# A change to a kernel

A Trainium2 kernel in Tile for eight cores. Each change is traced through the code before it is run; then its result is given, and at the end why.

## The inputs

From the reference program:

~~~python
D_MODEL = 1024
BATCH = 1
SEQ = 1024
DEPTH = 2
CHUNK = 64
N_A = max(1, DEPTH // 2)
N_B = DEPTH - N_A
GDN_HEADS = 8
GDN_HEAD_DIM = 128
GDN_WIDTH = GDN_HEADS * GDN_HEAD_DIM
CONV_WIDTH = 4
SB_HEADS = 16
SB_HEAD_DIM = 64
SB_WIDTH = SB_HEADS * SB_HEAD_DIM
Q_BLOCK = 128
EPS = 1e-6
kernel_name = "yoco_gdn_stickbreaking_trunk"
_drawn_inputs = setup_float32
def setup_float32(seed: int = 0) -> dict:
    key = jax.random.key(0)
    ks = jax.random.split(key, 24)
    D = D_MODEL
    nrm = lambda k, shape, s: jax.random.normal(k, shape, jnp.float32) * s
    dt = jnp.exp(jax.random.uniform(ks[8], (N_A, GDN_HEADS), minval=np.log(1e-3), maxval=np.log(1e-1)))
    return {
        "x": nrm(ks[0], (BATCH, SEQ, D), 1.0),
        "c": nrm(ks[1], (BATCH, D), 1.0),
        "norm_g": 1.0 + nrm(ks[2], (DEPTH, D), 0.02),
        "w_ada": nrm(ks[3], (DEPTH, D, 3 * D), 0.5 * D ** -0.5),
        "b_ada": nrm(ks[4], (DEPTH, 3 * D), 0.02),
        "w_in_a": nrm(ks[5], (N_A, D, 4 * GDN_WIDTH + 2 * GDN_HEADS), D ** -0.5),
        "conv_w_a": nrm(ks[6], (N_A, CONV_WIDTH, 3 * GDN_WIDTH), CONV_WIDTH ** -0.5),
        "a_log_a": jnp.log(jax.random.uniform(ks[7], (N_A, GDN_HEADS), minval=1.0, maxval=16.0)),
        "dt_bias_a": dt + jnp.log(-jnp.expm1(-dt)),
        "o_gain_a": 1.0 + nrm(ks[9], (N_A, GDN_HEAD_DIM), 0.02),
        "w_out_a": nrm(ks[10], (N_A, GDN_WIDTH, D), GDN_WIDTH ** -0.5),
        "kv_norm_g": 1.0 + nrm(ks[11], (D,), 0.02),
        "w_ada_kv": nrm(ks[12], (D, 2 * D), 0.5 * D ** -0.5),
        "b_ada_kv": nrm(ks[13], (2 * D,), 0.02),
        "w_kv": nrm(ks[14], (D, 2 * SB_WIDTH), D ** -0.5),
        "k_gain": 1.0 + nrm(ks[15], (SB_HEAD_DIM,), 0.02),
        "w_in_b": nrm(ks[16], (N_B, D, 2 * SB_WIDTH), D ** -0.5),
        "q_gain_b": 1.0 + nrm(ks[17], (N_B, SB_HEAD_DIM), 0.02),
        "w_out_b": nrm(ks[18], (N_B, SB_WIDTH, D), SB_WIDTH ** -0.5),
    }
def setup_float32(seed=0):
    import zlib
    import numpy as np
    out = dict(_drawn_inputs(seed))
    spreads = {}
    factors = {'norm_g': 7.725,
     'b_ada': 2.929,
     'o_gain_a': 8.0,
     'kv_norm_g': 8.0,
     'b_ada_kv': 8.0,
     'k_gain': 8.0,
     'q_gain_b': 8.0}
    for name, (base, spread) in spreads.items():
        noise = np.random.default_rng([zlib.crc32(name.encode()), seed]).standard_normal(out[name].shape)
        drawn = base * np.exp(spread * noise) if base else spread * noise
        out[name] = __import__('jax').numpy.asarray(drawn.astype(out[name].dtype))
    for name, factor in factors.items():
        out[name] = (out[name] * factor).astype(out[name].dtype)
    return out
def setup_inputs():
    return {k: jnp.asarray(v).astype(jnp.bfloat16) for k, v in setup_float32(0).items()}
~~~

## The kernel

This version passes the check below.

~~~python
from concourse import mybir
import concourse.bass as bass
ACT = mybir.ActivationFunctionType
OP = mybir.AluOpType
AX = mybir.AxisListType
ET_ = mybir.EngineType
BF = mybir.dt.bfloat16
HF = mybir.dt.float16
F32 = mybir.dt.float32
G8 = [list(range(8))]
AXES = ("core_a", "core_b", "hbm")
def input_shard_spec():
    return {
        "w_ada": (None, None, AXES),
        "w_ada_kv": (None, AXES),
        "a_log_a": (None, AXES),
        "dt_bias_a": (None, AXES),
    }
def kernel(tc, ins, outs):
    nc = tc.nc
    with tc.manual_schedule(engines={ET_.PE, ET_.SP}):
        body(tc, nc, ins, outs)
def run_interleaved(main, fill, n=1):
    for _ in main:
        for _ in range(n):
            next(fill, None)
    for _ in fill:
        pass
def body(tc, nc, ins, outs):
    V, S, P, T, Y = nc.vector, nc.scalar, nc.gpsimd, nc.tensor, nc.sync
    out = outs[0]
    pools = {}
    def open_pool(name, **kw):
        cm = tc.sbuf_pool(name=name, **kw)
        pools[name] = cm
        return cm.__enter__()
    def close_pool(name):
        pools.pop(name).__exit__(None, None, None)
    sb = open_pool("sb", bufs=1)
    wk = open_pool("wk", bufs=2)
    pp_cm = tc.psum_pool(name="ps", bufs=8)
    pp = pp_cm.__enter__()
    pa = open_pool("pa", bufs=1)
    def bank(dt=F32, n=None):
        return pp.tile([128, n or (512 if dt == F32 else 1024)], dt, name="b", tag="b")
    def t_(shape, dt, name, tag=None, pool=None, at=None):
        if at is None:
            return (pool or sb).tile(shape, dt, name=name, tag=tag or name)
        return pa.tile(shape, dt, name=name, tag=tag or name, offset=at)
    def flat(ap):
        return ap.rearrange("p a b -> p (a b)")
    def after(ins_, dep, reason):
        tc.add_manual_dep(ins_.ins, dep.ins.name, mybir.DependencyInfo(mybir.DependencyClass.Sync, mybir.DependencyReason.DATA), reason=reason)
    O_X = 0
    O_H = O_X + 16384
    O_W = O_H + 16384
    O_A0 = O_W + 8256
    O_PRE = O_A0 + 6144
    O_ACT = O_PRE + 6336
    O_DG = O_ACT + 6144
    O_ET = O_DG + 3072
    O_M1 = O_ET + 4096
    O_STG = O_M1 + 10240
    O_G0 = O_STG + 6144
    O_TH = O_G0 + 2048
    x = ins["x"]
    def rows(ap):
        return ap.rearrange("(a b) -> a b", b=128)
    start = tc.manual_schedule(engines={ET_.PE, ET_.SP, ET_.Pool, ET_.DVE, ET_.Activation})
    start.__enter__()
    RC = t_([8, 128], BF, "RC", at=O_PRE + 4096)
    Y.dma_start(out=RC[:], in_=rows(ins["c"][0, :]))
    wada_src = ins["w_ada"].rearrange("l (k p) c -> p k l c", p=128)
    wada0 = t_([128, 8, 384], BF, "wada0", at=O_A0)
    Y.dma_start(out=wada0[:], in_=wada_src[:, :, 0, :])
    R0 = t_([32, 128], BF, "R0", at=O_PRE + 4352)
    Y.dma_start(out=R0[0:24, :], in_=rows(ins["b_ada"][0, :]))
    Y.dma_start(out=R0[24:32, :], in_=rows(ins["norm_g"][0, :]))
    pid = Y.partition_id()
    xown = t_([128, 1024], BF, "xown")
    Y.dma_start(out=xown[:], in_=x[0, bass.ds(pid * 128, 128), :])
    xt = [t_([128, 1024], BF, f"x{i}", at=O_X + 2048 * i) for i in range(8)]
    def load_x(i):
        return Y.dma_start(out=xt[i][:], in_=x[0, 128 * i : 128 * i + 128, :])
    for i in range(4):
        load_x(i)
    zer = t_([128, 512], BF, "zer", at=O_PRE + 2048 * 3)
    V.memset(zer[:], 0.0)
    def warm(n, w=512, src=None):
        wb = bank()
        z = zer if src is None else src
        for _ in range(n):
            T.matmul(wb[:, 0:w], lhsT=z[:, 0:128], rhs=z[:, 0:w], start=True, stop=True)
    mod0 = t_([128, 8, 4], F32, "mod0")
    cc0 = tc.collective(replica_groups=G8, shared_outs=[mod0[:]], sems=1)
    cc = cc0.__enter__()
    warm(6)
    idn = t_([128, 128], BF, "idn")
    P.memset(idn[:], 0.0)
    P.affine_select(out=idn[:], in_=idn[:], pattern=[[-1, 128]], compare_op=OP.not_equal, fill=1.0, base=0, channel_multiplier=1)
    idh = t_([128, 128], HF, "idh")
    V.tensor_copy(idh[:], idn[:])
    mhalf = t_([128, 16], F32, "mhalf")
    P.memset(mhalf[:], -0.5)
    ones = t_([128, 128], BF, "ones")
    P.memset(ones[:], 1.0)
    U = t_([128, 128], BF, "U")
    P.affine_select(out=U[:], in_=ones[:], pattern=[[1, 128]], compare_op=OP.is_ge, fill=0.0, base=0, channel_multiplier=-1)
    NU = t_([128, 128], BF, "NU")
    P.tensor_scalar(NU[:], U[:], -1.0, None, OP.mult)
    SU = t_([128, 128], HF, "SU")
    P.affine_select(out=SU[:], in_=ones[:], pattern=[[1, 128]], compare_op=OP.is_ge, fill=0.0, base=-1, channel_multiplier=-1)
    z1 = wk.tile([128, 128], BF, name="dgt", tag="dgt", bufs=4)
    P.memset(z1[:], 0.0)
    mpos = t_([128, 128], BF, "mpos")
    P.affine_select(out=mpos[:], in_=z1[:], pattern=[[1, 128]], compare_op=OP.is_ge, fill=1e30, base=0, channel_multiplier=-1)
    mkeep = t_([128, 128], BF, "mkeep")
    P.affine_select(out=mkeep[:], in_=z1[:], pattern=[[-1, 128]], compare_op=OP.is_ge, fill=-1e9, base=-1, channel_multiplier=1)
    masks = {}
    def make_mask(b_):
        m = wk.tile([128, 64], HF, name="mw", tag="mw")
        n2 = 64 // b_
        P.memset(m[:], 1.0)
        mv = m[:].rearrange("p (g j) -> p g j", j=b_)
        P.affine_select(out=mv, in_=mv, pattern=[[-2 * b_, n2], [0, b_]], compare_op=OP.is_ge, fill=0.0, base=-b_, channel_multiplier=1)
        P.affine_select(out=mv, in_=mv, pattern=[[2 * b_, n2], [0, b_]], compare_op=OP.is_ge, fill=0.0, base=2 * b_ - 1, channel_multiplier=-1)
        m4 = t_([128, 256], HF, f"mm{b_}")
        P.tensor_copy(m4[:].rearrange("p (a b) -> p a b", a=4), m[:].unsqueeze(1).to_broadcast([128, 4, 64]))
        masks[b_] = m4
    rc = bank(BF)
    T.transpose(rc[:, 0:8], RC[:], idn[0:8, 0:8])
    thc = t_([128, 8], F32, "thc")
    S.activation(thc[:], rc[:, 0:8], ACT.Tanh, scale=0.5)
    ca = t_([128, 8], HF, "ca")
    V.scalar_tensor_tensor(ca[:], thc[:], 1.0, rc[:, 0:8], OP.add, OP.mult)
    warm(8)
    mp = bank()
    for j in range(3):
        for k in range(8):
            T.matmul(mp[:, j : j + 1], lhsT=wada0[:, k, 128 * j : 128 * j + 128], rhs=ca[:, k : k + 1], start=(k == 0), stop=(k == 7))
    LV = (1, 2, 4, 8, 16, 32, 64)
    ev = t_([128, 7], F32, "ev")
    for l, b_ in enumerate(LV):
        V.reduce_sum(ev[:, l : l + 1], idn[:].rearrange("p (g h j) -> p g h j", h=2, j=b_)[:, :, 0, :], AX.XY)
    Ys = [t_([128, 4, 128], HF, f"Y{h}") for h in range(2)]
    for h in range(2):
        V.memset(Ys[h][:], 0.0)
    dt32 = t_([128, 2], F32, "dt32")
    xs = [t_([128, 1024], HF, f"xs{i}", at=O_STG + 2048 * i if i < 3 else O_M1 + 2048 * (i - 3)) for i in range(8)]
    def rsqrt_(o, i_, scale):
        n = i_.shape[1]
        P.tensor_scalar(o, i_, scale, 1e-6, OP.mult, OP.add)
        P.tensor_tensor(o, o, mhalf[:, 0:n], OP.pow)
    mod0s = t_([128, 4], F32, "mod0s")
    ssx = t_([128, 3], F32, "ssx")
    jx = [t_([128, 512], BF, f"jx{i}", at=O_PRE + 1024 * i) for i in range(2)]
    S.activation(jx[0][:], xown[:, 0:512], ACT.Square, accum_out=ssx[:, 0:1])
    V.scalar_tensor_tensor(jx[1][:], xown[:, 512:1024], 1.0, xown[:, 512:1024], OP.mult, OP.mult, accum_out=ssx[:, 1:2])
    rs_op = P.tensor_tensor(ssx[:, 2:3], ssx[:, 0:1], ssx[:, 1:2], OP.add)
    rsqrt_(mod0s[:, 3:4], ssx[:, 2:3], 1.0 / 1024)
    V.tensor_scalar(mod0s[:, 0:3], mp[:, 0:3], 0.5, None, OP.mult)
    (r,) = cc.sems
    cc.remote_dma_broadcast_einops(mod0[:], mod0s[:], remote_sem=r, repeat="R p f -> S p R f")
    cc.wait_inc(r, 16, acquire=[mod0[:]])
    cc0.__exit__(None, None, None)
    trig0 = cc.last_trigger
    def behind(d, dep=None):
        after(d, trig0 if dep is None else dep, "behind a send")
    for i in range(4, 8):
        behind(load_x(i), rs_op)
    wz = t_([128, 8, 130], BF, "wz", at=O_W)
    wq3 = [t_([128, 8, 128], BF, f"wq{q}", at=O_W + 2112 + 2048 * q) for q in range(3)]
    wina = ins["w_in_a"][0, :, :].rearrange("(k p) c -> p k c", p=128)
    RCW = t_([12, 128], BF, "RCW")
    cw = ins["conv_w_a"][0, :, :]
    for qi in (1, 0, 2):
        behind(Y.dma_start(out=RCW[4 * qi : 4 * qi + 4, :], in_=cw[:, bass.ds(pid * 128 + 1024 * qi, 128)]))
    dtf = t_([128, 2], BF, "sc2")
    behind(Y.dma_start(out=dtf[:, 0:1], in_=ins["a_log_a"][0:1, 0:1].to_broadcast([128, 1])))
    behind(Y.dma_start(out=dtf[:, 1:2], in_=ins["dt_bias_a"][0:1, 0:1].to_broadcast([128, 1])))
    for j in range(2):
        behind(Y.dma_start(out=wz[:, :, 128 + j : 129 + j], in_=wina[:, :, bass.ds(pid + 4096 + 8 * j, 1)]))
    behind(Y.dma_start(out=wz[:, :, 0:128], in_=wina[:, :, bass.ds(pid * 128 + 3072, 128)]))
    for q in (1, 0, 2):
        behind(Y.dma_start(out=wq3[q][:], in_=wina[:, :, bass.ds(pid * 128 + 1024 * q, 128)]))
    rp0 = bank(BF)
    T.transpose(rp0[:, 0:32], R0[:], idn[0:32, 0:32])
    RT0 = t_([128, 32], F32, "RT0")
    V.tensor_copy(RT0[:], rp0[:, 0:32])
    warm(4)
    rsx = mod0[:, :, 3]
    m0 = t_([128, 24], F32, "m0")
    sc0 = t_([128, 8], F32, "sc0")
    def scale_x(i, eng):
        if eng is S:
            S.activation(xs[i][:], xt[i][:], ACT.Copy, scale=mod0[:, i, 3:4])
            return
        eng.tensor_scalar(xs[i][:], xt[i][:], mod0[:, i, 3:4], None, OP.mult)
    for b_ in LV:
        make_mask(b_)
    scale_x(0, V)
    scale_x(1, S)
    scale_x(2, V)
    V.tensor_tensor(m0[:].rearrange("p (r j) -> p r j", j=3), mod0[:, :, 0:3], RT0[:, 0:24].rearrange("p (r j) -> p r j", j=3), OP.add)
    V.scalar_tensor_tensor(sc0[:], m0[:, 8:16], 1.0, RT0[:, 24:32], OP.add, OP.mult)
    scale_x(4, V)
    scale_x(3, S)
    hT = [[t_([128, 512], HF, f"hT{k}_{hh}", at=O_H + 8192 * hh + 1024 * k) for k in range(8)] for hh in range(2)]
    def trans_x(hh):
        bs = [bank(HF) for _ in range(4)]
        for i in range(4):
            for k in range(8):
                c0 = 512 * (k % 2) + 128 * i
                T.transpose(bs[k // 2][:, c0 : c0 + 128], xs[4 * hh + i][:, 128 * k : 128 * k + 128], idh[:])
            if hh == 0:
                warm(1)
        return bs
    def evac_x(hh, b, g, eng):
        for k in (2 * g, 2 * g + 1):
            src = b[:, 512 * (k % 2) : 512 * (k % 2) + 512]
            if eng is S:
                S.activation(hT[hh][k][:], src, ACT.Identity, scale=sc0[:, k : k + 1], bias=m0[:, k : k + 1])
            else:
                V.tensor_scalar(hT[hh][k][:], src, sc0[:, k : k + 1], m0[:, k : k + 1], OP.mult, OP.add)
    bx0 = trans_x(0)
    evac_x(0, bx0[0], 0, S)
    evac_x(0, bx0[1], 1, S)
    evac_x(0, bx0[2], 2, V)
    scale_x(5, V)
    evac_x(0, bx0[3], 3, V)
    scale_x(6, V)
    scale_x(7, V)
    bx1 = trans_x(1)
    rpc = bank(BF)
    T.transpose(rpc[:, 0:12], RCW[:], idn[0:12, 0:12])
    RTC = t_([128, 12], F32, "RTC")
    V.tensor_copy(RTC[:], rpc[:, 0:12])
    V.tensor_copy(dt32[:], dtf[:])
    ea = t_([128, 1], F32, "ea")
    S.activation(ea[:], dt32[:, 0:1], ACT.Exp)
    evac_x(1, bx1[0], 0, V)
    evac_x(1, bx1[3], 3, S)
    evac_x(1, bx1[1], 1, V)
    evac_x(1, bx1[2], 2, V)
    R = t_([64, 128], BF, "R")
    P.memset(R[:], 0.0)
    behind(Y.dma_start(out=R[0:24, :], in_=rows(ins["b_ada"][1, :])))
    behind(Y.dma_start(out=R[24:40, :], in_=rows(ins["b_ada_kv"])))
    behind(Y.dma_start(out=R[40:48, :], in_=rows(ins["norm_g"][1, :])))
    behind(Y.dma_start(out=R[48:56, :], in_=rows(ins["kv_norm_g"])))
    for j in range(2):
        behind(Y.dma_start(out=R[56:57, 64 * j : 64 * j + 64], in_=ins["k_gain"].rearrange("(o a) -> o a", o=1)))
        behind(Y.dma_start(out=R[57:58, 64 * j : 64 * j + 64], in_=ins["q_gain_b"][0:1, :]))
    behind(Y.dma_start(out=R[58:59, :], in_=ins["o_gain_a"][0:1, :]))
    wada1 = t_([128, 8, 384], BF, "wada1", at=O_M1)
    behind(Y.dma_start(out=wada1[:], in_=wada_src[:, :, 1, :]))
    wadk = t_([128, 8, 256], BF, "wadk", at=O_M1 + 6144)
    behind(Y.dma_start(out=wadk[:], in_=ins["w_ada_kv"].rearrange("(k p) c -> p k c", p=128)))
    dcv = [t_([128, 4, 128], HF, f"dcv{q}", at=O_DG + 1024 * q) for q in range(3)]
    def taps(q):
        for j in range(4):
            P.tensor_scalar(dcv[q][:, j, :], idn[:], RTC[:, 4 * q + j : 4 * q + j + 1], None, OP.mult)
    taps(1)
    gates = [t_([128, 1024], HF, "gate0", at=O_G0), t_([128, 1024], HF, "gate1", at=O_ET)]
    def gate_gen(gi, mm, eng):
        for hh in range(2):
            b = bank()
            for i in range(4):
                k = 4 * hh + i
                dgt = wk.tile([128, 128], HF, name="dgt", tag="dgt", bufs=4)
                eng.tensor_scalar(dgt[:], idn[:], mm[:, 16 + k : 17 + k], None, OP.mult)
                T.matmul(b[:, 128 * i : 128 * i + 128], lhsT=ones[:], rhs=dgt[:], start=True, stop=True)
            S.copy(gates[gi][:, 512 * hh : 512 * hh + 512], b[:])
            yield
    Xs, XTs = [], []
    for h in range(2):
        for nm, l in (("X", Xs), ("XT", XTs)):
            t = t_([128, 4, 128], HF, f"{nm}s{h}", at=O_X + 12288 + 2048 * (nm == "X") + 1024 * h)
            V.tensor_copy(t[:], idh[:].unsqueeze(1).to_broadcast([128, 4, 128]))
            l.append(t)
    pre = [[t_([128, 515], HF, f"pre{qi}_{hh}", at=O_PRE + 1056 * (3 * hh + qi)) for qi in range(3)] for hh in range(2)]
    act = [[t_([128, 512], HF, f"act{qi}_{hh}", at=O_ACT + 1024 * (3 * hh + qi)) for qi in range(3)] for hh in range(2)]
    for q in range(3):
        V.memset(pre[0][q][:, 0:3], 0.0)
    zs = t_([128, 8, 128], HF, "zs", at=O_A0 + 4096)
    zab = t_([128, 8, 2], F32, "zab")
    zbanks = {}
    def th_tile(n=512):
        return wk.tile([128, n], F32, name="th", tag="th")
    def zab_proj(hh):
        for i2 in range(2):
            b = bank()
            for i in range(2):
                c0 = 128 * (2 * i2 + i)
                for k in range(8):
                    T.matmul(b[:, 130 * i : 130 * i + 130], lhsT=hT[hh][k][:, c0 : c0 + 128], rhs=wz[:, k, :], start=(k == 0), stop=(k == 7))
            b3 = b[:, 0:260].rearrange("p (a c) -> p a c", c=130)
            t0 = 4 * hh + 2 * i2
            V.tensor_copy(zab[:, t0 : t0 + 2, :], b3[:, :, 128:130])
            zbanks[t0] = b3
    def zsilu(t0):
        b3 = zbanks.pop(t0)[:, :, 0:128]
        th = th_tile(256)
        t3 = th[:].rearrange("p (a c) -> p a c", a=2)
        S.activation(t3, b3, ACT.Tanh, scale=0.5)
        V.scalar_tensor_tensor(zs[:, t0 : t0 + 2, :], t3, 1.0, b3, OP.add, OP.mult)
    def proj(hh, qi, eng):
        b = bank()
        for k in range(8):
            T.matmul(b[:], lhsT=wq3[qi][:, k, :], rhs=hT[hh][k][:], start=(k == 0), stop=(k == 7))
            if k % 2 == 1:
                yield
        (S.copy if eng is S else V.tensor_copy)(pre[hh][qi][:, 3:515], b[:])
        if hh == 0:
            P.tensor_copy(pre[1][qi][:, 0:3], pre[0][qi][:, 512:515])
    def conv(hh, qi):
        b = bank()
        for j in range(4):
            T.matmul(b[:], lhsT=dcv[qi][:, j, :], rhs=pre[hh][qi][:, j : j + 512], start=(j == 0), stop=(j == 3))
            if j % 2 == 1:
                yield
        th = th_tile()
        S.activation(th[:], b[:], ACT.Tanh, scale=0.5)
        yield
        V.scalar_tensor_tensor(act[hh][qi][:], th[:], 1.0, b[:], OP.add, OP.mult)
    def run(g):
        for _ in g:
            pass
    beta = t_([128, 8], F32, "beta")
    ya = t_([128, 8], F32, "ya")
    zab_proj(0)
    zsilu(0)
    zsilu(2)
    run(proj(0, 1, S))
    gg = gate_gen(0, m0, P)
    zab_proj(1)
    S.activation(ya[:], zab[:, :, 1], ACT.Softplus, bias=dt32[:, 1:2])
    ghi = t_([128, 8], BF, "ghi")
    V.tensor_scalar(ghi[:], ya[:], ea[:, 0:1], None, OP.mult)
    glo = t_([128, 8], BF, "glo")
    V.scalar_tensor_tensor(glo[:], ya[:], ea[:, 0:1], ghi[:], OP.mult, OP.subtract)
    S.activation(beta[:], zab[:, :, 0], ACT.Tanh, scale=0.5)
    P.tensor_scalar(beta[:], beta[:], 0.5, 0.5, OP.mult, OP.add)
    k1 = proj(1, 1, V)
    run(k1)
    k0c = conv(0, 1)
    run(k0c)
    b = bank()
    T.matmul(b[:, 0:8], lhsT=U[:], rhs=ghi[:], start=True, stop=False)
    T.matmul(b[:, 0:8], lhsT=U[:], rhs=glo[:], start=False, stop=True)
    T.matmul(b[:, 8:16], lhsT=ones[:], rhs=ghi[:], start=True, stop=False)
    T.matmul(b[:, 8:16], lhsT=ones[:], rhs=glo[:], start=False, stop=True)
    eg2 = t_([128, 16], F32, "eg2")
    S.activation(eg2[:], b[:, 0:16], ACT.Exp, scale=-1.0)
    eg, egl = eg2[:, 0:8], eg2[:, 8:16]
    gc = t_([128, 8], F32, "gc")
    V.tensor_copy(gc[:], b[:, 0:8])
    kd0 = t_([128, 8], F32, "kd0")
    V.tensor_sub(kd0[:], gc[:], b[:, 8:16])
    S.activation(kd0[:], kd0[:], ACT.Exp)
    ET = [t_([128, 4, 128], HF, f"ET{h}", at=O_ET + 1024 * h) for h in range(2)]
    ETs = [t_([128, 4, 128], HF, f"ETs{h}", at=O_ET + 2048 + 1024 * h) for h in range(2)]
    def decay(h):
        b = bank()
        for i in range(4):
            n = 4 * h + i
            o = b[:, 128 * i : 128 * i + 128]
            hi, lo = ghi[:, n : n + 1].to_broadcast([128, 128]), glo[:, n : n + 1].to_broadcast([128, 128])
            T.matmul(o, lhsT=hi, rhs=U[:], start=True, stop=False)
            T.matmul(o, lhsT=lo, rhs=U[:], start=False, stop=False)
            T.matmul(o, lhsT=NU[:], rhs=hi, start=False, stop=False)
            T.matmul(o, lhsT=NU[:], rhs=lo, start=False, stop=False)
            T.matmul(o, lhsT=idn[:], rhs=mpos[:], start=False, stop=True)
        S.activation(flat(ET[h][:]), b[:], ACT.Exp, scale=-1.0)
        V.tensor_tensor(ETs[h][:], ET[h][:], SU[:].unsqueeze(1).to_broadcast([128, 4, 128]), OP.mult)
    decay(0)
    next(gg, None)
    next(gg, None)
    next(gg, None)
    taps(0)
    taps(2)
    k1c = conv(1, 1)
    run(k1c)
    ss = t_([128, 16], F32, "ss")
    nb2 = t_([128, 8], F32, "nb2")
    rk = t_([128, 8], F32, "rk")
    ik = t_([128, 8], F32, "ik")
    brk = t_([128, 8], F32, "brk")
    nbrk = t_([128, 8], F32, "nbrk")
    kd = t_([128, 8], F32, "kd")
    HT = {}
    for j, nm in enumerate(("NT", "ke", "kdec", "Qd", "attT", "dM")):
        HT[nm] = [t_([128, 4, 128], HF, f"{nm}{h}", at=O_X + 2048 * j + 1024 * h) for h in range(2)]
    HT["vb"] = [t_([128, 4, 128], HF, f"vb{h}", at=O_A0 + 1024 * h) for h in range(2)]
    for j, nm in enumerate(("u", "wn", "MT", "QT", "og")):
        HT[nm] = [t_([128, 4, 128], HF, f"{nm}{h}", at=O_H + 2048 * j + 1024 * h) for h in range(2)]
    Sb = [t_([128, 128], HF, f"Sb{n}", at=O_A0 + 2048 + 256 * n) for n in range(8)]
    ogT = t_([128, 8, 128], HF, "ogT", at=O_PRE)
    so = t_([128, 8], F32, "so")
    e2 = t_([128, 8], F32, "e2")
    fr = t_([128, 8], F32, "fr")
    RT = t_([128, 64], F32, "RT")
    def bc(ap, n=4):
        return ap.unsqueeze(2).to_broadcast([128, n, 128])
    def v4(b):
        return b[:, 0:512].rearrange("p (a b) -> p a b", a=4)
    def sumsq(h, qi, eng):
        a_ = act[h][qi]
        sq = wk.tile([128, 512], HF, name="sq", tag="sq")
        eng.tensor_tensor(sq[:], a_[:], a_[:], OP.mult)
        b = bank(n=8)
        for i in range(4):
            T.matmul(b[:, i : i + 1], lhsT=sq[:, 128 * i : 128 * i + 128], rhs=ones[:, 0:1], start=True, stop=True)
        o = 8 * (qi == 0) + 4 * h
        V.tensor_scalar(ss[:, o : o + 4], b[:, 0:4], 4e-6, None, OP.add)
    def gram(h):
        c4 = slice(4 * h, 4 * h + 4)
        ak = act[h][1]
        b = bank()
        for i in range(4):
            T.matmul(b[:, 128 * i : 128 * i + 128], lhsT=ak[:, 128 * i : 128 * i + 128], rhs=ak[:, 128 * i : 128 * i + 128], start=True, stop=True)
        sumsq(h, 1, V)
        V.reciprocal(nb2[:, c4], ss[:, c4])
        V.scalar_tensor_tensor(nb2[:, c4], nb2[:, c4], -1.0, beta[:, c4], OP.mult, OP.mult)
        for i in range(4):
            V.scalar_tensor_tensor(HT["NT"][h][:, i, :], b[:, 128 * i : 128 * i + 128], nb2[:, 4 * h + i : 4 * h + i + 1], ETs[h][:, i, :], OP.mult, OP.mult)
        P.tensor_tensor(rk[:, c4], ss[:, c4], mhalf[:, 0:4], OP.pow)
        P.tensor_tensor(ik[:, c4], ss[:, c4], rk[:, c4], OP.mult)
        P.tensor_scalar(ik[:, c4], ik[:, c4], 0.5, None, OP.mult)
        P.tensor_tensor(brk[:, c4], beta[:, c4], rk[:, c4], OP.mult)
        P.tensor_scalar(nbrk[:, c4], brk[:, c4], -1.0, None, OP.mult)
        P.tensor_tensor(kd[:, c4], kd0[:, c4], rk[:, c4], OP.mult)
    def trans4(a_):
        b = bank(HF, n=512)
        for i in range(4):
            T.transpose(b[:, 128 * i : 128 * i + 128], a_[:, 128 * i : 128 * i + 128], idh[:])
        return v4(b)
    def scale4(dst, src, sc, h):
        for i in range(4):
            S.activation(dst[:, i, :], src[:, i, :], ACT.Copy, scale=sc[:, 4 * h + i : 4 * h + i + 1])
    def prep_k(h):
        c4 = slice(4 * h, 4 * h + 4)
        bk = trans4(act[h][1])
        yield
        scale4(HT["ke"][h], bk, eg, h)
        V.tensor_tensor(HT["kdec"][h][:], bk, bc(kd[:, c4]), OP.mult)
        for i in range(4):
            P.tensor_scalar(HT["dM"][h][:, i, :], idh[:], egl[:, 4 * h + i : 4 * h + i + 1], None, OP.mult)
        yield
    def prep_v(h):
        c4 = slice(4 * h, 4 * h + 4)
        bv = trans4(act[h][2])
        yield
        V.tensor_tensor(HT["vb"][h][:], bv, bc(ik[:, c4]), OP.mult)
    def prep_q(h):
        c4 = slice(4 * h, 4 * h + 4)
        aq, ak, av = act[h]
        b = bank()
        for i in range(4):
            T.matmul(b[:, 128 * i : 128 * i + 128], lhsT=ak[:, 128 * i : 128 * i + 128], rhs=aq[:, 128 * i : 128 * i + 128], start=True, stop=True)
        yield
        for i in range(4):
            V.scalar_tensor_tensor(HT["attT"][h][:, i, :], b[:, 128 * i : 128 * i + 128], rk[:, 4 * h + i : 4 * h + i + 1], ET[h][:, i, :], OP.mult, OP.mult)
        bq = trans4(aq)
        yield
        scale4(HT["Qd"][h], bq, eg, h)
        yield
        sumsq(h, 0, V)
        V.tensor_scalar(e2[:, c4], ss[:, 8 + 4 * h : 12 + 4 * h], 4.0 * 128 * 1e-6, None, OP.mult)
    def cols(t, lb, par):
        return t.rearrange("p a (g h j) -> p (a g) h j", h=2, j=lb)[:, :, par, :]
    def cols1(t, lb, par):
        return t.rearrange("p (g h j) -> p g h j", h=2, j=lb)[:, :, par, :]
    def solve_level(h, l):
        lb = LV[l]
        NT, X, XT = HT["NT"][h], Xs[h], XTs[h]
        b = bank(n=256)
        for i in range(4):
            T.matmul(b[:, 64 * i : 64 * i + 64], lhsT=NT[:, i, :], rhs=cols1(X[:, i, :], lb, 0), start=True, stop=True)
        Yt = Ys[h]
        V.tensor_tensor(cols(Yt[:], lb, 0), b[:].rearrange("p (g j) -> p g j", j=lb), masks[lb][:].rearrange("p (g j) -> p g j", j=lb), OP.mult)
        yield
        b2 = bank(n=256)
        for i in range(4):
            T.matmul(b2[:, 64 * i : 64 * i + 64], lhsT=Yt[:, i, :], rhs=cols1(XT[:, i, :], lb, 1), start=True, stop=True)
        if lb < 64:
            b3 = bank(n=256)
            for i in range(4):
                o = b3[:, 64 * i : 64 * i + 64]
                T.matmul(o, lhsT=idh[:], rhs=cols1(X[:, i, :], lb, 0), start=True, stop=False)
                T.matmul(o, lhsT=XT[:, i, :], rhs=cols1(Yt[:, i, :], lb, 0), start=False, stop=True)
        xo_ = cols(XT[:], lb, 1)
        V.scalar_tensor_tensor(xo_, b2[:].rearrange("p (g j) -> p g j", j=lb), ev[:, l : l + 1], xo_, OP.mult, OP.add)
        if lb < 64:
            S.copy(cols(X[:], lb, 0), b3[:].rearrange("p (g j) -> p g j", j=lb))
        yield
    def post(h):
        c4 = slice(4 * h, 4 * h + 4)
        XT = XTs[h]
        ke, vb, kdec, Qd, attT, dM = (HT[n][h] for n in ("ke", "vb", "kdec", "Qd", "attT", "dM"))
        u, wn, MT, QT = (HT[n][h] for n in ("u", "wn", "MT", "QT"))
        b = bank()
        for i in range(4):
            T.matmul(b[:, 128 * i : 128 * i + 128], lhsT=XT[:, i, :], rhs=ke[:, i, :], start=True, stop=True)
        V.tensor_tensor(wn[:], v4(b), bc(nbrk[:, c4]), OP.mult)
        b = bank()
        for i in range(4):
            T.matmul(b[:, 128 * i : 128 * i + 128], lhsT=XT[:, i, :], rhs=vb[:, i, :], start=True, stop=True)
        scale4(u, v4(b), brk, h)
        yield
        b = bank()
        for i in range(4):
            o = b[:, 128 * i : 128 * i + 128]
            T.matmul(o, lhsT=idh[:], rhs=dM[:, i, :], start=True, stop=False)
            T.matmul(o, lhsT=wn[:, i, :], rhs=kdec[:, i, :], start=False, stop=True)
        V.tensor_copy(flat(MT[:]), b[:])
        b = bank()
        for i in range(4):
            o = b[:, 128 * i : 128 * i + 128]
            T.matmul(o, lhsT=Qd[:, i, :], rhs=idh[:], start=True, stop=False)
            T.matmul(o, lhsT=wn[:, i, :], rhs=attT[:, i, :], start=False, stop=True)
        S.copy(flat(QT[:]), b[:])
        yield
    obs = {}
    def out_block(n):
        h, i = n // 4, n % 4
        attT, u, QT = (HT[nm][h] for nm in ("attT", "u", "QT"))
        ob = bank(n=128)
        T.matmul(ob[:], lhsT=attT[:, i, :], rhs=u[:, i, :], start=True, stop=(n == 0))
        if n > 0:
            T.matmul(ob[:], lhsT=QT[:, i, :], rhs=Sb[n][:], start=False, stop=True)
        j = wk.tile([128, 128], BF, name="jo", tag="jo")
        S.activation(j[:], ob[:], ACT.Square, scale=(4.0 / 128) ** 0.5, accum_out=so[:, n : n + 1])
        obs[n] = ob
    def out_scale(n):
        c2 = slice(n - 1, n + 1)
        P.tensor_tensor(fr[:, c2], so[:, c2], e2[:, c2], OP.add)
        P.tensor_tensor(fr[:, c2], fr[:, c2], mhalf[:, 0:2], OP.pow)
    def out_gate(n):
        for m in (n - 1, n):
            V.scalar_tensor_tensor(HT["og"][m // 4][:, m % 4, :], obs.pop(m)[:], fr[:, m : m + 1], zs[:, m, :], OP.mult, OP.mult)
    def out_trans(n):
        tb = bank(HF, n=256)
        for j, m in enumerate((n - 1, n)):
            T.transpose(tb[:, 128 * j : 128 * j + 128], HT["og"][m // 4][:, m % 4, :], idh[:])
        S.activation(flat(ogT[:, n - 1 : n + 1, :]), tb[:], ACT.Copy, scale=RT[:, 58:59])
    def scan():
        for n in range(8):
            h, i = n // 4, n % 4
            kdec, u, MT = (HT[nm][h] for nm in ("kdec", "u", "MT"))
            if n < 7:
                b = bank(n=128)
                T.matmul(b[:], lhsT=kdec[:, i, :], rhs=u[:, i, :], start=True, stop=(n == 0))
                if n > 0:
                    T.matmul(b[:], lhsT=MT[:, i, :], rhs=Sb[n][:], start=False, stop=True)
                V.tensor_copy(Sb[n + 1][:], b[:])
            out_block(n)
            if n % 2 == 1:
                out_scale(n)
            if n >= 3 and n % 2 == 1:
                out_gate(n - 2)
            if n >= 4 and n % 2 == 0:
                out_trans(n - 3)
            yield
        out_gate(7)
        out_trans(5)
        out_trans(7)
    def params_T():
        rp1 = bank(BF)
        T.transpose(rp1[:, 0:64], R[:], idn[0:64, 0:64])
        V.tensor_copy(RT[:], rp1[:, 0:64])
        yield
    mp1 = []
    def mod1_gen():
        mp = bank()
        for w, n, o in ((wada1, 3, 0), (wadk, 2, 3)):
            for j in range(n):
                for k in range(8):
                    T.matmul(mp[:, o + j : o + j + 1], lhsT=w[:, k, 128 * j : 128 * j + 128], rhs=ca[:, k : k + 1], start=(k == 0), stop=(k == 7))
                yield
        mod1s = t_([128, 8], F32, "mod1s")
        P.memset(mod1s[:], 0.0)
        V.tensor_scalar(mod1s[:, 0:5], mp[:, 0:5], 0.5, None, OP.mult)
        mod1 = t_([128, 8, 8], F32, "mod1")
        with tc.collective(replica_groups=G8, shared_outs=[mod1[:]], sems=1) as cc:
            (r,) = cc.sems
            cc.remote_dma_broadcast_einops(mod1[:], mod1s[:], remote_sem=r, repeat="R p f -> S p R f")
            cc.wait_inc(r, 16, acquire=[mod1[:]])
        mp1.extend([mod1])
        yield
    def mod1_use():
        mod1 = mp1[0]
        m1 = t_([128, 24], F32, "m1")
        P.tensor_tensor(m1[:].rearrange("p (r j) -> p r j", j=3), mod1[:, :, 0:3], RT[:, 0:24].rearrange("p (r j) -> p r j", j=3), OP.add)
        mk = t_([128, 16], F32, "mk")
        P.tensor_tensor(mk[:].rearrange("p (r j) -> p r j", j=2), mod1[:, :, 3:5], RT[:, 24:40].rearrange("p (r j) -> p r j", j=2), OP.add)
        sc1 = t_([128, 8], F32, "sc1")
        P.tensor_scalar(sc1[:], m1[:, 8:16], 1.0, None, OP.add)
        P.tensor_tensor(sc1[:], sc1[:], RT[:, 40:48], OP.mult)
        sck = t_([128, 8], F32, "sck")
        P.tensor_scalar(sck[:], mk[:, 8:16], 1.0, None, OP.add)
        P.tensor_tensor(sck[:], sck[:], RT[:, 48:56], OP.mult)
        kqg = t_([128, 1], F32, "kqg")
        P.tensor_scalar(kqg[:], RT[:, 56:57], 0.125, None, OP.mult)
        P.tensor_tensor(kqg[:], kqg[:], RT[:, 57:58], OP.mult)
        return m1, mk, sc1, sck, kqg
    woap = t_([128, 8, 1024], HF, "woap")
    wkv = t_([128, 8, 2048], BF, "wkv")
    winb = t_([128, 8, 2048], BF, "winb")
    def bulk_loads():
        big = [(wkv, ins["w_kv"][:, :], j) for j in (0, 1)] + [(winb, ins["w_in_b"][0, :, :], j) for j in (0, 1)]
        big += [(wkv, ins["w_kv"][:, :], j) for j in (2, 3)] + [(winb, ins["w_in_b"][0, :, :], j) for j in (2, 3)]
        for k in range(8):
            wst = t_([128, 1024], BF, f"woa{k}", at=O_STG + 2048 * (k % 3))
            behind(Y.dma_start(out=wst[:], in_=ins["w_out_a"][0, 128 * k : 128 * k + 128, :]))
            (V if k % 3 == 2 else P).tensor_tensor(woap[:, k, :], wst[:], gates[0][:], OP.mult)
            if k >= 2:
                load_big(*big.pop(0))
            yield
        for w in big:
            load_big(*w)
    def load_big(w, src, j):
        for k in range(0, 8, 2):
            behind(Y.dma_start(out=w[:, k : k + 2, 512 * j : 512 * j + 512], in_=src.rearrange("(k p) c -> p k c", p=128)[:, k : k + 2, 512 * j : 512 * j + 512]))
    decay(1)
    gram(0)
    gram(1)
    def solver(h):
        for l in range(7):
            yield from solve_level(h, l)
    def fill_v():
        yield from proj(0, 2, S)
        yield from proj(1, 2, S)
        yield from conv(0, 2)
        yield from conv(1, 2)
        yield from prep_v(0)
        yield from prep_v(1)
        yield from params_T()
        yield from mod1_gen()
    def fill_q():
        yield from prep_k(0)
        yield from proj(0, 0, S)
        yield from prep_k(1)
        yield from proj(1, 0, S)
        yield from conv(0, 0)
        yield from conv(1, 0)
        yield from prep_q(0)
        yield from prep_q(1)
    def z_gen():
        zsilu(4)
        yield
        zsilu(6)
        yield
    def both(*gens):
        gens = list(gens)
        while gens:
            for g_ in list(gens):
                try:
                    next(g_)
                except StopIteration:
                    gens.remove(g_)
                    continue
                yield
    f = both(fill_v(), fill_q(), z_gen())
    sv = [solver(0), solver(1)]
    bl = bulk_loads()
    for st_ in range(14):
        for h in range(2):
            next(sv[h], None)
            next(f, None)
            if st_ % 2 == 1:
                next(f, None)
        if st_ % 2 == 0:
            next(bl, None)
    run(sv[0])
    run(sv[1])
    run(f)
    run(bl)
    run(post(0))
    run(post(1))
    run(scan())
    ogA = t_([128, 8, 128], HF, "ogA", at=O_PRE + 2048)
    def a2a(dst, src):
        with tc.collective(replica_groups=G8, shared_outs=[dst[:]], sems=1) as cc:
            (r,) = cc.sems
            cc.remote_dma_broadcast_einops(dst[:], src[:], remote_sem=r, rearrange="R p S f -> S p R f")
            cc.wait_inc(r, 16, acquire=[dst[:]])
        return cc.last_trigger
    trig1 = a2a(ogA, ogT)
    m1, mk, sc1, sck, kqg = mod1_use()
    run(gate_gen(1, m1, V))
    wobp = t_([128, 8, 1024], HF, "wobp")
    wobs = []
    for k in range(8):
        wst = t_([128, 1024], BF, f"wob{k}", at=O_H + 2048 * k)
        behind(Y.dma_start(out=wst[:], in_=ins["w_out_b"][0, 128 * k : 128 * k + 128, :]), trig1)
        wobs.append(wst)
    warm(4, src=xown)
    x1 = t_([128, 1024], F32, "x1")
    ss1 = t_([128, 2], F32, "ss1")
    yb = []
    for hh in range(2):
        sl = slice(512 * hh, 512 * hh + 512)
        b = bank()
        T.matmul(b[:], lhsT=idn[:], rhs=xown[:, sl], start=True, stop=False)
        for k in range(8):
            T.matmul(b[:], lhsT=ogA[:, k, :], rhs=woap[:, k, sl], start=False, stop=(k == 7))
        j = wk.tile([128, 512], BF, name="j5", tag="th")
        S.activation(j[:], b[:], ACT.Square, accum_out=ss1[:, hh : hh + 1])
        yb.append(b)
    rs1 = t_([128, 1], F32, "rs1")
    V.tensor_add(rs1[:], ss1[:, 0:1], ss1[:, 1:2])
    rsqrt_(rs1[:], rs1[:], 1.0 / 1024)
    xn = t_([128, 1024], HF, "xn", at=O_PRE + 4096)
    V.tensor_scalar(xn[:, 0:512], yb[0][:], rs1[:, 0:1], None, OP.mult)
    S.activation(xn[:, 512:1024], yb[1][:], ACT.Copy, scale=rs1[:, 0:1])
    V.tensor_copy(x1[:, 0:512], yb[0][:])
    S.copy(x1[:, 512:1024], yb[1][:])
    bA, bB = bank(HF), bank(HF)
    for b in (bA, bB):
        for k in range(8):
            T.transpose(b[:, 128 * k : 128 * k + 128], xn[:, 128 * k : 128 * k + 128], idh[:])
    hk = [t_([128, 128], HF, f"hk{k}") for k in range(8)]
    hq = [t_([128, 128], HF, f"hq{k}") for k in range(8)]
    for k in range(8):
        V.tensor_scalar(hk[k][:], bA[:, 128 * k : 128 * k + 128], sck[:, k : k + 1], mk[:, k : k + 1], OP.mult, OP.add)
        S.activation(hq[k][:], bB[:, 128 * k : 128 * k + 128], ACT.Identity, scale=sc1[:, k : k + 1], bias=m1[:, k : k + 1])
    start.__exit__(None, None, None)
    for k in range(8):
        V.tensor_tensor(wobp[:, k, :], wobs[k][:], gates[1][:], OP.mult)
    close_pool("pa")
    pb = open_pool("pb", bufs=1, reuse_waits="tile")
    st = {n: t_([128, 8, 128], HF, n, pool=pb) for n in ("kTs", "qTs", "vs", "zTs", "kTa", "qTa", "va", "zTa", "o2", "oA")}
    kTs, qTs, vs, zTs, kTa, qTa, va, zTa, o2, oA = st.values()
    def proj1(h, w, c0):
        b = bank()
        for k in range(8):
            T.matmul(b[:], lhsT=h[k][:], rhs=w[:, k, c0 : c0 + 512], start=(k == 0), stop=(k == 7))
        return b
    def head_norm(b):
        b3 = b[:].rearrange("p (a d) -> p a d", d=64)
        s2 = pb.tile([128, 8, 64], F32, name="s2", tag="s2", bufs=2)
        S.activation(s2[:], b3, ACT.Square)
        ssh = wk.tile([128, 8], F32, name="ssh", tag="ssh")
        V.reduce_sum(ssh[:], s2[:], AX.X)
        rsh = wk.tile([128, 8], F32, name="rsh", tag="rsh")
        rsqrt_(rsh[:], ssh[:], 1.0 / 64)
        nb = pb.tile([128, 512], HF, name="nb", tag="nb", bufs=4)
        V.tensor_tensor(nb[:].rearrange("p (a d) -> p a d", d=64), b3, rsh[:].unsqueeze(2).to_broadcast([128, 8, 64]), OP.mult)
        return nb
    def to_T(nb, dst, hh, scale):
        tb = bank(HF, n=512)
        for i in range(4):
            T.transpose(tb[:, 128 * i : 128 * i + 128], nb[:, 128 * i : 128 * i + 128], idh[:])
        o = flat(dst[:, 4 * hh : 4 * hh + 4, :])
        if scale is None:
            S.copy(o, tb[:])
        else:
            S.activation(o, tb[:], ACT.Copy, scale=scale)
    nk0 = head_norm(proj1(hk, wkv, 0))
    nk1 = head_norm(proj1(hk, wkv, 512))
    nq0 = head_norm(proj1(hq, winb, 0))
    nq1 = head_norm(proj1(hq, winb, 512))
    to_T(nk0, kTs, 0, kqg[:, 0:1])
    to_T(nk1, kTs, 1, kqg[:, 0:1])
    a2a(kTa, kTs)
    bv0 = proj1(hk, wkv, 1024)
    to_T(nq0, qTs, 0, None)
    bv1 = proj1(hk, wkv, 1536)
    to_T(nq1, qTs, 1, None)
    a2a(qTa, qTs)
    S.copy(flat(vs[:, 0:4, :]), bv0[:])
    V.tensor_copy(flat(vs[:, 4:8, :]), bv1[:])
    a2a(va, vs)
    zz = []
    for hh in range(2):
        b = proj1(hq, winb, 1024 + 512 * hh)
        sg = pb.tile([128, 512], F32, name="sg", tag="sg", bufs=2)
        S.activation(sg[:], b[:], ACT.Sigmoid)
        z_ = pb.tile([128, 512], HF, name="zz", tag="zz", bufs=2)
        V.tensor_tensor(z_[:], b[:], sg[:], OP.mult)
        zz.append(z_)
    for hh in range(2):
        to_T(zz[hh], zTs, hh, None)
    a2a(zTa, zTs)
    kflat = flat(kTa[:])
    def att_logits(i, h):
        n = 128 * (i + 1)
        hp = slice(64 * h, 64 * h + 64)
        keep = pb.tile([128, 1024], F32, name="keep", tag="keep", bufs=3)
        for c0 in range(0, n, 512):
            cw_ = min(512, n - c0)
            b = bank()
            T.matmul(b[:, 0:cw_], lhsT=qTa[hp, i, :], rhs=kflat[hp, c0 : c0 + cw_], start=True, stop=(c0 + cw_ < n))
            if c0 + cw_ == n:
                T.matmul(b[:, cw_ - 128 : cw_], lhsT=idn[:], rhs=mkeep[:], start=False, stop=True)
            S.activation(keep[:, c0 : c0 + cw_], b[:, 0:cw_], ACT.Sigmoid, scale=-1.0)
        A = pb.tile([128, 1040], F32, name="A", tag="A", bufs=3)
        P.memset(A[:, n : n + 1], 1.0)
        kr = keep[:, 0:n][:, ::-1]
        V.tensor_tensor_scan(A[:, 0:n][:, ::-1], kr, kr, 1.0, OP.mult, OP.bypass)
        w = pb.tile([128, 1024], HF, name="w", tag="w", bufs=3)
        P.tensor_tensor(w[:, 0:n], A[:, 1 : n + 1], A[:, 0:n], OP.subtract)
        return w
    def att_trans(i, h, w):
        n = 128 * (i + 1)
        tb = bank(HF)
        for s in range(i + 1):
            T.transpose(tb[:, 128 * s : 128 * s + 128], w[:, 128 * s : 128 * s + 128], idh[:])
        wT = pb.tile([128, 1024], HF, name="wT", tag="wT", bufs=3)
        S.copy(wT[:, 0:n], tb[:, 0:n])
        return wT
    oTs = {}
    def att_out(i, h, wT):
        hp = slice(64 * h, 64 * h + 64)
        if h == 0:
            oTs[i] = bank(n=128)
        oT = oTs[i]
        for s in range(i + 1):
            T.matmul(oT[hp, :], lhsT=va[:, s, hp], rhs=wT[:, 128 * s : 128 * s + 128], start=(s == 0), stop=(s == i))
        if h == 1:
            V.tensor_tensor(o2[:, i, :], oT[:], zTa[:, i, :], OP.mult)
    units = [(i, h) for i in range(7, -1, -1) for h in range(2)]
    ws, wts = {}, {}
    for step in range(len(units) + 4):
        if step < len(units):
            ws[step] = att_logits(*units[step])
        if 0 <= step - 2 < len(units):
            wts[step - 2] = att_trans(*units[step - 2], ws.pop(step - 2))
        if 0 <= step - 3 < len(units):
            att_out(*units[step - 3], wts.pop(step - 3))
    a2a(oA, o2)
    xo = t_([128, 1024], BF, "xo", pool=pb)
    for hh in range(2):
        sl = slice(512 * hh, 512 * hh + 512)
        b = bank()
        for k in range(8):
            T.matmul(b[:], lhsT=oA[:, k, :], rhs=wobp[:, k, sl], start=(k == 0), stop=(k == 7))
        V.tensor_tensor(xo[:, sl], b[:], x1[:, sl], OP.add)
    xall = t_([128, 8, 1024], BF, "xall", tag="wkv")
    with tc.collective(replica_groups=G8, shared_outs=[xall[:]], sems=1) as cc:
        (r,) = cc.sems
        cc.remote_dma_broadcast_einops(xall[:], xo[:], remote_sem=r, repeat="R p f -> S p R f")
        cc.wait_inc(r, 16, acquire=[xall[:]])
    for i in range(8):
        (Y if i % 2 else S).dma_start(out=out[0, 128 * i : 128 * i + 128, :], in_=xall[:, i, :])
    close_pool("pb")
    pp_cm.__exit__(None, None, None)
    close_pool("wk")
    close_pool("sb")
~~~

## The check

Each version is built for the chip and then run in the instruction-level simulator with its race detector on. The run must end, and the outputs must be finite and agree with the reference within bounds. A version can fail by a data race, a semaphore race, a deadlock, NaN or inf, wrong values, a read of memory that it has not written, or a refusal by the build. The simulator fills memory that was never written with NaN and refuses most reads of bytes that still belong to an earlier tile. Tile gives a tile its slot at its first write; tiles of one tag take their slots in the order in which the code first writes them, while other ready work may be reordered; a deadlock over slots is found when the kernel is built.

## Change 1, to the kernel above

~~~diff
--- before.py
+++ after.py
@@ -1,5 +1,7 @@
 from concourse import mybir
 import concourse.bass as bass
+from concourse.libnrt import get_dma_mask_from_physical
+from concourse.replica_groups import PhysicalAddress, logical_to_physical_core_id
 ACT = mybir.ActivationFunctionType
 OP = mybir.AluOpType
 AX = mybir.AxisListType
@@ -20,6 +22,16 @@
     nc = tc.nc
     with tc.manual_schedule(engines={ET_.PE, ET_.SP}):
         body(tc, nc, ins, outs)
+def phys_of(arm, rank):
+    chip = arm.logical - arm.logical % 8
+    return logical_to_physical_core_id(chip + rank, arm.node_id_4, trn_type="TRN2")
+def to_root(arm, rank):
+    return PhysicalAddress.from_phys(phys_of(arm, rank), node_id=arm.node_id_4)
+def engines_of(arm, rank):
+    return get_dma_mask_from_physical(int(arm) % 128, phys_of(arm, rank))
+def arrivals(arm):
+    here = phys_of(arm, 0)
+    return sum(bin(get_dma_mask_from_physical(phys_of(arm, r), here)).count("1") for r in range(8))
 def run_interleaved(main, fill, n=1):
     for _ in main:
         for _ in range(n):
@@ -831,19 +843,27 @@
             att_out(*units[step - 3], wts.pop(step - 3))
     a2a(oA, o2)
     xo = t_([128, 1024], BF, "xo", pool=pb)
+    xall = t_([128, 8, 1024], BF, "xall", tag="wkv")
     for hh in range(2):
         sl = slice(512 * hh, 512 * hh + 512)
         b = bank()
         for k in range(8):
             T.matmul(b[:], lhsT=oA[:, k, :], rhs=wobp[:, k, sl], start=(k == 0), stop=(k == 7))
         V.tensor_tensor(xo[:, sl], b[:], x1[:, sl], OP.add)
-    xall = t_([128, 8, 1024], BF, "xall", tag="wkv")
-    with tc.collective(replica_groups=G8, shared_outs=[xall[:]], sems=1) as cc:
-        (r,) = cc.sems
-        cc.remote_dma_broadcast_einops(xall[:], xo[:], remote_sem=r, repeat="R p f -> S p R f")
-        cc.wait_inc(r, 16, acquire=[xall[:]])
-    for i in range(8):
-        (Y if i % 2 else S).dma_start(out=out[0, 128 * i : 128 * i + 128, :], in_=xall[:, i, :])
+    with tc.collective(replica_groups=G8, shared_outs=[xall[:]], sems=2) as cc:
+        for arm in tc.SwitchCoreId([ET_.Pool], n=512):
+            me = arm.logical % 8
+            root = to_root(arm, 0)
+            for hh in range(2):
+                sl = slice(512 * hh, 512 * hh + 512)
+                cc.remote_dma(xall[:, me, sl], xo[:, sl], remote_sem=cc.sems[hh], pid=root.pnc, routing_id=root.rid, dma_engine_mask=engines_of(arm, 0))
+            if me == 0:
+                for hh in range(2):
+                    cc.wait_inc(cc.sems[hh], arrivals(arm), acquire=[xall[:, :, 512 * hh : 512 * hh + 512]])
+    for hh in range(2):
+        sl = slice(512 * hh, 512 * hh + 512)
+        for i in range(8):
+            (Y if i % 2 else S).dma_start(out=out[0, 128 * i : 128 * i + 128, sl], in_=xall[:, i, sl])
     close_pool("pb")
     pp_cm.__exit__(None, None, None)
     close_pool("wk")
~~~

### Trace

1. The diff, hunk by hunk.
 - Imports: two library helpers, `get_dma_mask_from_physical` and `logical_to_physical_core_id`.
 - New functions `phys_of`, `to_root`, `engines_of` and `arrivals`: address, engine mask and expected semaphore count for a send to rank 0.
 - `xall = t_([128, 8, 1024], BF, "xall", tag="wkv")` moves above the final projection. Same shape, same tag.
 - The last collective: one semaphore becomes two. The broadcast becomes two `cc.remote_dma` calls per core, under a switch on the core id on Pool. The wait sits under `if me == 0`.
 - Stores: 8 stores of [128, 1024] become 16 of [128, 512], halves outer and ranks inner, alternating Scalar and Sync queues.

2. The moved `xall`. Does the earlier `tile()` call take the slot of `wkv` too soon? A slot is given at the first write, not at the call. The last readers of `wkv` are the matmuls of `proj1(hk, wkv, 1536)`, written long before. The tile takes 8*1024*2 = 16384 bytes per partition and the slot is 8*2048*2 = 32768. No space is added. The move by itself changes nothing.

3. The projection loop. For hh = 0 the matmuls fill a bank and `V.tensor_tensor(xo[:, sl], b[:], x1[:, sl], OP.add)` writes columns 0 to 511. For hh = 1 it writes columns 512 to 1023. One input is in PSUM and one in SBUF, and the output is bf16 in SBUF, which is legal. These lines are unchanged, so `xo` is fully written before both sends read it.

4. The sends, by core. Arm me = 0 sends `xo[:, 0:512]` to `xall[:, 0, 0:512]` and `xo[:, 512:1024]` to `xall[:, 0, 512:1024]`, both at root = rank 0. Arm me = 3 sends to `xall[:, 3, 0:512]` and `xall[:, 3, 512:1024]`, again at rank 0. Arm me = 7 does the same at index 7. Do two senders overlap? The second index is `me`, distinct for each core, and the halves are disjoint. On rank 0 the union is all of [128, 8, 1024], each element named once.

5. Semaphore counts. `cc.sems[0]` collects the hh = 0 sends of eight ranks and `cc.sems[1]` the hh = 1 sends. `arrivals` on rank 0 adds the set bits of the mask from rank r to rank 0 for r = 0 to 7. `engines_of` forms its mask from `int(arm) % 128` as source and `phys_of(arm, 0)` as destination. If `int(arm)` is the physical id, the two counts name the same masks. The old wait was 16 for eight senders, which fits two engines per pair, 8*2 = 16. The body of the mask helper is not printed.

 Can a wait be met by a mixture of increments? The Trainium skill's DMA page warns that two transfers sharing a semaphore make an intermediate count ambiguous. Here the wait asks for the full total over all senders, and each half has its own semaphore, so no subset of that half's increments reaches it. On rank 0 the halves are complete when the waits pass.

6. The stores on rank 0. The store for hh = 0, i = 0 reads `xall[:, 0, 0:512]`; the middle one for hh = 0, i = 5 reads `xall[:, 5, 0:512]`; the last, hh = 1, i = 7, reads `xall[:, 7, 512:1024]`. Each lies in a region named by one of the two `acquire` arguments. The DRAM targets `out[0, 128*i : 128*i+128, sl]` are 16 disjoint blocks covering the 1024 by 1024 output. Rank 0 reads fully arrived data.

7. The same stores on rank 3. Who writes `xall` there? The old line was `cc.remote_dma_broadcast_einops(xall[:], xo[:], remote_sem=r, repeat="R p f -> S p R f")`, which delivered every rank's `xo` to every rank, and `cc.wait_inc(r, 16, acquire=[xall[:]])` ran on every rank. Both are removed.

 In the new code every arm uses `root = to_root(arm, 0)`, so `phys_of(arm, 0)` is the physical id of `chip + 0` in every arm. Arm 3's own block goes to rank 0 as well, not into rank 3's SBUF. No other line writes bytes of `xall`. So on ranks 1 to 7 not one byte of the local `xall` is written.

8. Are the stores confined to rank 0? The loop `for hh in range(2):` with `(Y if i % 2 else S).dma_start(out=out[0, 128 * i : 128 * i + 128, sl], in_=xall[:, i, sl])` stands outside both the `with` and the `for arm in tc.SwitchCoreId` block. The program is the same for all eight cores, and only what is inside an arm differs. So ranks 1 to 7 issue all 16 stores. On them no wait for arrivals comes first, since `if me == 0` excludes them, and no arrival would ever come.

9. What the bytes hold on rank 3. The tag is `wkv`, so the slot's last local writer is `load_big(wkv, ...)`. Its 32768 bytes per partition hold bf16 weights of `w_kv`, and the first 16384 are now named `xall`. The store with hh = 0, i = 0 thus reads bytes that belong to the earlier tile `wkv`. The check refuses most reads of bytes that still belong to an earlier tile. Were such bytes instead cleared to the unwritten state, the read would be of memory never written, which is the same class of fault. Were neither tracked, the outputs of ranks 1 to 7 would be weights and not the result.

10. Remaining places. Does a non-root rank hang? Its arm in the new switch has no `cc.wait_inc`, and no cycle appears. Does rank 0 receive into `xall` before its slot is free? The collective names `shared_outs=[xall[:]]`; how it announces readiness is not printed, and the earlier collectives use the same form. Halved stores carry 1024 bytes per row, above the 512 bytes at which the Trainium skill's DMA page places line rate, so nothing there breaks.

11. Weighing. The send to rank 0, its counts and its stores hold together on the printed lines. The fault is that the stores run on every core while the data now reaches one. It occurs on every schedule for ranks 1 to 7, at their first store from `xall`. It precedes any comparison of values. The one way past it is a check that looks only at rank 0 and lets stale reads by other ranks go, which the stated refusal of stale bytes speaks against. The forecast is a stale or unwritten read, with wrong values as second choice.

Verdict before the run: it reads memory that it has not written, or goes out of bounds (chance of passing: 23 in 100).

### Result

The version read memory that it had not written, or went out of bounds.

~~~text
concourse.bass_interp.WorkerFailure: Worker process crashed during simulation: 3 (exit code 1), 4 (exit code 1), 5 (exit code 1), 6 (exit code 1), 7 (exit code 1), 8 (exit code 1)
Worker 3 raised RuntimeError: Attempt to read data for sbuf tensor xall_2298 (id: 352) accessed memory that's potentially conflicting with
- wkv_742 (line 60, id: 182)
(The other workers' errors are in this exception's `raised`, and on stderr.)
~~~

## Trying a fix

Steps 7 to 9 found it. The message has `xall_2298` (id 352) read over `wkv_742` (id 182, made at line 60, the `tile` call in `t_`), in worker 3. A repair can confine the stores to the arm that receives, on the engine of that switch, Pool.

~~~diff
--- before.py
+++ after.py
@@ -861,8 +861,8 @@
                 for hh in range(2):
                     cc.wait_inc(cc.sems[hh], arrivals(arm), acquire=[xall[:, :, 512 * hh : 512 * hh + 512]])
-    for hh in range(2):
-        sl = slice(512 * hh, 512 * hh + 512)
-        for i in range(8):
-            (Y if i % 2 else S).dma_start(out=out[0, 128 * i : 128 * i + 128, sl], in_=xall[:, i, sl])
+                for hh in range(2):
+                    sl = slice(512 * hh, 512 * hh + 512)
+                    for i in range(8):
+                        P.dma_start(out=out[0, 128 * i : 128 * i + 128, sl], in_=xall[:, i, sl])
     close_pool("pb")
     pp_cm.__exit__(None, None, None)
~~~

Only rank 0 now reads `xall`, and inside its arm each store waits for that arm's count on its half. Pool may issue plain DMAs, and both sends precede them in its arm. No space is added. Two risks remain: a collective may not admit ordinary DMAs, and the check may compare the output of ranks 1 to 7, which stays unwritten. The second risk weighs most, since the passing kernel stored everywhere. Chance of passing: 60 in 100.

The patched version passed the check.

The run confirms that with the stores in rank 0's arm no stale read remains, and that the check accepts plain Pool DMAs there and no stores from other ranks. It does not show what any other core's `out` holds, nor anything of a chip, where the patched version was not run. The patch cures the fault. It gives up alternating the stores over the Scalar and Sync queues; a switch naming those engines is another place to mend, untried.

## Why change 1 failed

The deciding rule is the checker's, given with the check: it refuses most reads of bytes that still belong to an earlier tile, these stores' reads among them. `tag="wkv"` in a pool with `bufs=1` puts `xall` on those bytes.

In the original kernel the stores from `xall` were safe because `repeat="R p f -> S p R f"` pushed every `xo` to every core, and the stores waited there for all 16 increments.

A chip has no such check: by the code, the non-root cores would store `w_kv` weights as output (not run). Whether `out` is one shared buffer or one per core is not printed.

The trace in hindsight. The forecast was right, by the real cause: step 7 found `xall` unwritten off the root and step 8 found the stores outside the arms.

Step 8 is false in "no wait for arrivals comes first": after the join the stores wait for the largest announced count, which padding meets there. Step 5 leans on "the waits pass", and step 7 says that the old `cc.wait_inc` "ran on every rank", but nothing executes at `wait_inc`; the stores themselves wait. Step 1 counts two imports and leaves out the third, `PhysicalAddress`.

The result settles step 9: stale `wkv` bytes, not unwritten ones. Step 11's "ranks 1 to 7" is seven cores, while the message lists six workers, 3 to 8; numbering from 1 is likely, and worker 2 goes unmentioned. Step 5 could not read the mask helper's body and left its count open; the patched version's pass, with the sends unchanged, supports its count.

To carry over. When a broadcast becomes a send to one core, check that every later read of the destination tile is limited to that core, or that something else writes the tile on each other core that reads it; a count declared in the root's arm does not fill the tile on the others.
